# A change to a kernel

A Trainium2 kernel in raw Bass. Each change is traced through the code before it is run; then its result is given, and at the end why.

## The inputs

From the reference program:

~~~python
D_MODEL = 1024
BATCH = 1
SEQ = 256
DEPTH = 2
ATTN_WIDTH = D_MODEL // 2
HEAD_DIM = 64
N_ATTN_HEADS = ATTN_WIDTH // HEAD_DIM
DILATED_PATTERNS = ((128, 1), (512, 4), (2048, 16))
REL_BUCKETS = 32
REL_MAX_DISTANCE = 1024
SSM_WIDTH = D_MODEL - ATTN_WIDTH
SSM_GROUP = 16
SSM_GROUPS = SSM_WIDTH // SSM_GROUP
SSM_STATE = 64
STEP_MIN = 1e-3
STEP_MAX = 1e-1
PEER_HEADS = 8
PEER_KEYS = 128
PEER_EXPERTS = PEER_KEYS * PEER_KEYS
PEER_QUERY_DIM = 128
PEER_TOPK = 16
PEER_CHUNK = 128
EPS = 1e-6
NEG_INF = -1e30
kernel_name = "hybrid_dilated_attn_s5_peer_encoder"
_drawn_inputs = setup_inputs
def setup_inputs(seed: int = 0) -> dict:
    key = jax.random.key(seed)
    ks = jax.random.split(key, 24)
    f32 = jnp.float32
    def nrm(k, shape, scale):
        return jax.random.normal(k, shape, f32) * scale
    mix_in = 3 * ATTN_WIDTH + SSM_WIDTH
    ssm_shape = (DEPTH, 2, SSM_GROUPS, SSM_STATE)
    return {
        "x": nrm(ks[0], (BATCH, SEQ, D_MODEL), 1.0),
        "w_in": nrm(ks[1], (DEPTH, D_MODEL, mix_in), D_MODEL ** -0.5),
        "w_out": nrm(ks[2], (DEPTH, D_MODEL, D_MODEL), D_MODEL ** -0.5),
        "rel_bias": nrm(ks[3], (REL_BUCKETS, N_ATTN_HEADS), 0.5),
        "g_attn": 1.0 + nrm(ks[4], (DEPTH, ATTN_WIDTH), 0.05),
        "g_ssm": 1.0 + nrm(ks[5], (DEPTH, SSM_WIDTH), 0.05),
        "norm_mix": 1.0 + nrm(ks[6], (DEPTH, D_MODEL), 0.05),
        "norm_ffn": 1.0 + nrm(ks[7], (DEPTH, D_MODEL), 0.05),
        "lam_re": -0.5 + nrm(ks[8], ssm_shape, 0.01),
        "lam_im": math.pi * jnp.arange(SSM_STATE, dtype=f32) + nrm(ks[9], ssm_shape, 0.01),
        "log_step": jax.random.uniform(ks[10], (DEPTH, 2, SSM_GROUPS), f32,
                                       minval=math.log(STEP_MIN), maxval=math.log(STEP_MAX)),
        "b_re": nrm(ks[11], (DEPTH, 2, SSM_GROUPS, SSM_STATE, SSM_GROUP), (2 * SSM_GROUP) ** -0.5),
        "b_im": nrm(ks[12], (DEPTH, 2, SSM_GROUPS, SSM_STATE, SSM_GROUP), (2 * SSM_GROUP) ** -0.5),
        "c_re": nrm(ks[13], (DEPTH, 2, SSM_GROUPS, SSM_GROUP, SSM_STATE), (2 * SSM_STATE) ** -0.5),
        "c_im": nrm(ks[14], (DEPTH, 2, SSM_GROUPS, SSM_GROUP, SSM_STATE), (2 * SSM_STATE) ** -0.5),
        "d_skip": nrm(ks[15], (DEPTH, SSM_WIDTH), 1.0),
        "w_glu": nrm(ks[16], (DEPTH, SSM_WIDTH, 2 * SSM_WIDTH), SSM_WIDTH ** -0.5),
        "w_query": nrm(ks[17], (DEPTH, D_MODEL, PEER_HEADS * PEER_QUERY_DIM), D_MODEL ** -0.5),
        "sub_keys": nrm(ks[18], (DEPTH, 2, PEER_HEADS, PEER_KEYS, PEER_QUERY_DIM // 2),
                         (PEER_QUERY_DIM // 2) ** -0.5),
        "expert_u": nrm(ks[19], (DEPTH, PEER_EXPERTS, D_MODEL), D_MODEL ** -0.5),
        "expert_v": nrm(ks[20], (DEPTH, PEER_EXPERTS, D_MODEL), PEER_HEADS ** -0.5),
        "norm_final": 1.0 + nrm(ks[21], (D_MODEL,), 0.05),
    }
def setup_inputs(seed=0):
    import zlib
    import numpy as np
    out = dict(_drawn_inputs(seed))
    spreads = {}
    factors = {}
    for name, (base, spread) in spreads.items():
        noise = np.random.default_rng([zlib.crc32(name.encode()), seed]).standard_normal(out[name].shape)
        drawn = base * np.exp(spread * noise) if base else spread * noise
        out[name] = __import__('jax').numpy.asarray(drawn.astype(out[name].dtype))
    for name, factor in factors.items():
        out[name] = (out[name] * factor).astype(out[name].dtype)
    return out
~~~

## The kernel

This version passes the check below. Parts that the changes do not touch are left out, as marked.

~~~python
import concourse.bass as bass
from concourse import mybir
from contextlib import ExitStack
F32 = mybir.dt.float32
F32R = mybir.dt.float32r
U32 = mybir.dt.uint32
ALU = mybir.AluOpType
ACT = mybir.ActivationFunctionType
AX = mybir.AxisListType
P = 128
D = 1024
S = 256
DEPTH = 2
AW = 512
HD = 64
NH = 8
NQ = 4
DC = D // P
TT = S // P
NT = 8
PAIRS = NT // 2
PH = 8
PK = 128
TOPK = 16
EPS = 1e-6
ROUND = 12582912.0
GRID14 = 768.0
TWO_PI_A = 6.28125
TWO_PI_B = 0.0019353071795864769
INV_TWO_PI = 0.15915494309189535
TWO_PI_BELOW = 6.28318501
HALF_PI = 1.5707963267948966
LOWEST = -3.0e38
NCONST = 3 * P + 32
TOEP = 2 * S
HEAD_UPS = 6
EARLY = HEAD_UPS * PH
AHEAD = 8
# ... lines 39 to 49 left out
def encoder(nc, x, w_in, w_out, w_glu, w_query, keys, expert_u, expert_v, rel_bias, gains,
            norm_final, ssm_par, ssm_b, ssm_c, consts, bucket_rows, out):
    ctx = ExitStack()
    with ctx:
# ... lines 54 to 57 left out
        cst = sb("cst", [P, NCONST])
        ident, antiident, iota = cst[:, 0:P], cst[:, P:2 * P], cst[:, 2 * P:3 * P]
        steps_ab = cst[:, 3 * P:3 * P + 32]
        iota16 = cst[:, 2 * P:2 * P + TOPK]
# ... lines 62 to 64 left out
        eps_c, half_pi_c, one_c = tiny[:, 0:1], tiny[:, 1:2], tiny[:, 2:3]
# ... lines 66 to 73 left out
        v_raw_all = sb("v_raw", [P, 2 * D])
        v_raw = [v_raw_all[:, i * D:(i + 1) * D] for i in range(2)]
        u_all = v_raw_all[:, :].rearrange("p (q r t) -> p q r t", q=NQ, r=2)
        act_w = sb("act_w", [P, 2, S])
        c_more = sb("c_more", [P, 3, NT, 32])
        hot1 = [v_raw[b // 2][:, b % 2 * HOT * PK:(b % 2 + 1) * HOT * PK].rearrange("p (j n) -> p j n", j=HOT)
# ... lines 80 to 85 left out
        early_raw = [u_raw[i][:, :, :].rearrange("p k n -> p (k n)") for i in range(2)] + v_raw
        arena = sb("arena", [P, PK * S])
        gates = arena[:, :].rearrange("p (c t) -> p c t", t=S)
        at = [0]
        def take(words):
            at[0] += words
            assert at[0] <= PK * S
# ... lines 93 to 98 stand in the diff
        slots = take(4 * S)
        c_raw = slots[:, 0:NT * 2 * 32].rearrange("p (n r m) -> p n r m", n=NT, r=2)
# ... lines 101 to 107 stand in the diff
        big = at[0]
        tab = take(2 * NT * S).rearrange("p (s n t) -> p s n t", s=2, n=NT)
        turn_f = take(2 * 2 * S)
        turn = turn_f.rearrange("p (s r t) -> p s r t", s=2, r=2)
        turn2 = take(2 * 2 * S).rearrange("p (s r t) -> p s r t", s=2, r=2)
        drive = take(2 * 2 * S).rearrange("p (s r t) -> p s r t", s=2, r=2)
        state = take(2 * 2 * S).rearrange("p (s r t) -> p s r t", s=2, r=2)
        outc_a = take(2 * 2 * S).rearrange("p (s r t) -> p s r t", s=2, r=2)
        outs_a = take(2 * 2 * S).rearrange("p (s r t) -> p s r t", s=2, r=2)
# ... lines 117 to 122 left out
        b_f = take(NT * 2 * P)
        b_sb = b_f.rearrange("p (n r m) -> p n r m", n=NT, r=2)
        mixT = b_f.rearrange("p (k t) -> p k t", k=DC)
        c_sb0 = take(3 * NT * 32).rearrange("p (j n m) -> p j n m", j=3, n=NT)
# ... lines 127 to 139 stand in the diff
        hT = hT_f.rearrange("p (k t) -> p k t", k=DC)
        mixn = hT_f.rearrange("p (a n) -> p a n", a=TT)
        wq_slot = b_f.rearrange("p (s k n) -> p s k n", s=2, k=DC)
        at[0] = big + DC * D + TT * D + NT * 2 * P
        assert big + DC * D + TT * D >= EARLY * S
        key_slot = take(2 * P).rearrange("p (s n) -> p s n", s=2)
        def again(words):
            return take(words)
# ... lines 148 to 165 left out
        assert at[0] <= stat_end - 32
# ... lines 167 to 177 left out
        s_const = sem("s_const")
        s_memset = sem("s_memset")
# ... lines 180 to 186 left out
        s_par = sem("s_par")
# ... lines 188 to 194 left out
        s_p1 = sem("s_p1")
        s_p2 = sem("s_p2")
        s_p3 = sem("s_p3")
# ... lines 198 to 269 left out
        s_wt = sem("s_wt")
# ... lines 271 to 274 left out
        block = ctx.enter_context(nc.Block())
        def col(ap, i, n=1):
            return ap[:, bass.ds(i, n)]
        def over(ap, n):
# ... lines 279 to 287 stand in the diff
            overlap = bass.AP(toep_d, 0, [[1, P], [TOEP, NH], [1, 3 * P]])
            def load_u(l, c, s):
                sp.dma_start(u_raw[s][:, :, :], expert_u[bass.ds(l * PK + c, 1), :, :]
                             .rearrange("o p n -> (o p) n").rearrange("p (k n) -> p k n", k=DC)).then_inc(s_u_ld[s], 16)
            def load_v(l, c, dst, signal):
                sp.dma_start(dst, expert_v[bass.ds(l * PK + c, 1), :, :]
                             .rearrange("o p n -> (o p) n")).then_inc(signal, 16)
            def load_w(it, kind, n, signal):
                sp.dma_start(w_slot[:, kind:kind + n, :, :],
                             w_in[bass.ds(it, 1), :, kind * D:(kind + n) * D].rearrange("o p n -> (o p) n")
                             .rearrange("p (m k n) -> p m k n", m=n, k=DC)).then_inc(signal, 16)
            def load_c(it):
                sp.dma_start(c_raw, ssm_c[bass.ds(it, 1), :, :].rearrange("o p n -> (o p) n")
                             .rearrange("p (n r m) -> p n r m", n=NT, r=2)).then_inc(s_c_ld, 16)
            def load_b(it, half):
                sp.wait_ge(s_bu, NT * it + 4 + 4 * half)
                n = NT * P
                sp.dma_start(b_f[:, half * n:(half + 1) * n],
                             ssm_b[bass.ds(it, 1), :, half * n:(half + 1) * n].rearrange("o p n -> (o p) n"))\
                    .then_inc(s_b_ld[half], 16)
            def first_load(l, part):
                if part == 0:
                    load_w(l * NQ, 3, 1, s_w_u)
                elif part == 1:
                    load_w(l * NQ, 0, 2, s_w_qk)
                elif part == 2:
                    load_w(l * NQ, 2, 1, s_w_v)
                    load_c(l * NQ)
                else:
                    sp.dma_start(gain[:, :], gains[bass.ds(l, 1), :, :].rearrange("o p n -> (o p) n"))\
# ... lines 318 to 327 stand in the diff
                    sp.wait_ge(s_proj, 3 * it + 4)
                    load_w(it + 1, 3, 1, s_w_u)
                    load_b(it, 1)
# ... lines 331 to 340 left out
                sp.dma_start(w_glu_sb, w_glu[bass.ds(l, 1), :, :].rearrange("o p n -> (o p) n")
                             .rearrange("p (k n) -> p k n", k=4)).then_inc(s_wglu, 16)
                sp.wait_ge(s_y, 4 + (l + 1) * NT * NQ)
                sp.dma_start(w_out_sb, w_out[bass.ds(l, 1), :, :].rearrange("o p n -> (o p) n")
                             .rearrange("p (k n) -> p k n", k=DC)).then_inc(s_wout, 16)
                def first_u(k):
                    sp.dma_start(early_raw[k], expert_u[bass.ds(l * PK + k, 1), :, :]
# ... lines 348 to 353 left out
                def load_head(h, s):
                    ih = l * PH + h
                    sp.dma_start(wq_slot[:, s, :, :], w_query[bass.ds(ih, 1), :, :]
                                 .rearrange("o p n -> (o p) n").rearrange("p (k n) -> p k n", k=DC))\
                        .then_inc(s_wq[s], 16)
                    sp.dma_start(key_slot[:, s, :], keys[bass.ds(ih, 1), :, :]
# ... lines 360 to 363 left out
                def next_v(c, s):
                    sp.wait_ge(s_v_lo, l * PK + c - 1)
                    load_v(l, c, v_raw[s], s_v_ld[s])
                def early_v(c, k):
                    load_v(l, c, early_raw[k], s_vu_ld[k] if k < 2 else s_v_ld[k - 2])
                def early_u(c, k):
                    sp.dma_start(early_raw[k], expert_u[bass.ds(l * PK + c, 1), :, :]
# ... lines 371 to 381 left out
                with sp.Fori(0, PH // 2 - 1) as hp:
# ... lines 383 to 386 left out
                for c in range(EARLY, EARLY + AHEAD):
                    sp.wait_ge(s_u_lo, l * PK + c - (3 if c < EARLY + 2 else 1))
                    load_u(l, c, c % 2)
                for s in range(2):
                    sp.wait_ge(s_u_lo, l * PK + EARLY + AHEAD - 1 + s)
# ... lines 392 to 395 left out
                with sp.Fori(0, EARLY // 4 - 1) as i:
                    for k in range(4):
                        sp.wait_ge(s_v_lo, l * PK + i * 4 + k + 1)
                        early_v(i * 4 + k + 4, k)
                for s in range(2):
                    sp.wait_ge(s_v_lo, l * PK + EARLY - 3 + s)
# ... lines 402 to 414 stand in the diff
                        next_v(i * 2 + s + EARLY + 10, s)
                        next_u(i * 2 + s + EARLY + AHEAD + 10, s)
                for c in range(PK - AHEAD, PK):
                    next_v(c, c % 2)
            for part in range(4):
                first_load(0, part)
            with sp.Fori(0, DEPTH - 1) as l:
# ... lines 422 to 429 left out
        def _(pe):
            pe.wait_ge(s_const, 16)
# ... lines 432 to 441 left out
            with pe.Fori(0, DEPTH) as l:
# ... lines 443 to 469 left out
                def b_pair(q, p):
# ... lines 471 to 475 left out
                    pe.wait_ge(s_pp, it * NT + 2 * p + 2)
# ... lines 477 to 483 left out
                def c_pair(q, p):
# ... lines 485 to 488 left out
                    pe.wait_ge(s_outc, 2 + it * NT + 2 * p + 2)
                    pe.wait_ge(s_outs, 2 + it * NT + 2 * p + 2)
                    for j, (kind, part) in enumerate(((0, 0), (1, 1), (2, 0), (2, 1))):
                        for n in (2 * p, 2 * p + 1):
                            k, o = n % 4, n // 4 * S
                            src = (outc, outs, outs, outc)[j][n % 4]
                            m = pe.matmul(ps[32 * k:32 * k + 32, 7, o:o + S], c_sb[q % 2][:, kind, n, :],
                                          src[:, part, :], start=(j == 0), stop=(j == 3))
                            if j == 3:
                                m.then_inc(s_y, 1)
                def scores(q, head):
# ... lines 500 to 502 left out
                    for a in range(TT):
                        dst = ps[:, SCORE_BANK[head], a * S:(a + 1) * S]
                        pe.matmul(dst, antiident, bias[:, bass.ds(q * 2 + head, 1), P - a * P:P - a * P + S]
# ... lines 506 to 531 left out
                def attention(q, s, late):
                    if (s, late) == (0, True):
# ... lines 534 to 536 left out
                    if (s, late) == (1, False):
                        scores(q, 1)
                    if (s, late) == (2, False):
                        prob_transposes(q, 0)
                    if (s, late) == (2, True):
# ... lines 542 to 575 left out
                for a in range(TT):
                    for half in range(2):
                        for k in range(4):
                            m = pe.matmul(ps[:, 2 * a + half, :], yT[:, k, a * P:(a + 1) * P],
                                          w_glu_sb[:, k, half * AW:(half + 1) * AW],
# ... lines 581 to 617 left out
                def down(c, s, first=False, last=False):
                    n = l * PK + c
                    pe.wait_ge(s_v_lo, n + 1)
                    pe.wait_ge(s_wt, n + 1)
                    terms = ((0, 0), (0, 1), (1, 0))
                    for a in range(TT):
                        for j, (wp, vp) in enumerate(terms):
                            for half in range(2):
                                m = pe.matmul(ps[:, 2 * a + half, :], w_hl[s][:, wp, a * P:(a + 1) * P],
                                              v_hl[s][:, vp, half * 512:(half + 1) * 512],
                                              start=(first and j == 0), stop=(last and j == 2))
# ... lines 629 to 656 left out
                with pe.Fori(0, PH // 2 - 1) as hp:
# ... lines 658 to 672 left out
                for t in range(N_BATCH):
# ... lines 674 to 681 left out
                    if t % GAP_AHEAD == GAP_AHEAD - 3 and ahead < AHEAD:
# ... lines 683 to 686 left out
                assert ahead == AHEAD
                down(0, 0, first=True)
                down(1, 1)
                with pe.Fori(0, EARLY // 2 - 1) as i:
                    for s in range(2):
                        down(i * 2 + s + 2, s)
                with pe.Fori(0, (PK - EARLY) // 8 - 1) as i:
                    for j in range(8):
# ... lines 695 to 698 left out
                        up_ahead(c + AHEAD, j, early_hl[j % 2])
                for c in range(PK - AHEAD, PK):
                    down(c, c % 2, last=(c == PK - 1))
        @block.scalar
        def _(act):
            AHEAD_BANK = (6, 6, 7, 7, 4, 4, 5, 5)
            AHEAD_HALF = (0, 1, 0, 1, 0, 1, 0, 1)
            def fenced(func=ACT.Copy):
                act.activation(fence[0:1, 0:1], fence[0:1, 1:2], func)
# ... lines 708 to 718 stand in the diff
                table_of(ACT.Sqrt)
                act.wait_ge(s_layer, 1 + l)
                for a in range(TT):
                    act.wait_ge(s_xin, 16 * (a + 1))
                    squares(xs[:, a, :], D, a, turn_f)
# ... lines 724 to 738 stand in the diff
                    act.activation(tab[:, 1, tiles, :], tab[:, 0, tiles, :], ACT.Abs)
                    act.drain()
                    act.activation(tab[:, 0, tiles, :], tab[:, 0, tiles, :], ACT.Sin, scale=TWO_PI_BELOW)
                    act.activation(tab[:, 1, tiles, :], tab[:, 1, tiles, :], ACT.Sin, scale=-TWO_PI_BELOW,
                                   bias=half_pi_c).then_inc(s_tab, 1)
# ... lines 744 to 750 left out
                def copy_qk(q):
                    act.wait_ge(s_proj, 3 + 3 * (l * NQ + q) + 2)
                    act.activation(qT, ps[:, 0, 0:S], ACT.Copy, scale=HD ** -0.5)
# ... lines 754 to 759 left out
                def copy_c(q):
                    it = l * NQ + q
                    act.wait_ge(s_c_tmp, 1 + it + 1)
                    if q >= 2:
                        act.wait_ge(s_y, 4 + (it - 1) * NT)
                    act.activation(c_sb[q % 2][:, 0, :, :], c_tmp[:, 0, :, :], ACT.Copy)
                    act.activation(c_sb[q % 2][:, 1, :, :], c_tmp[:, 0, :, :], ACT.Copy, scale=-1.0)
                    act.activation(c_sb[q % 2][:, 2, :, :], c_tmp[:, 2, :, :], ACT.Copy).then_inc(s_c, 1)
                def exps(q, head):
                    act.wait_ge(s_max, (l * NQ + q) * 2 + head + 1)
                    for a in range(TT):
                        s = 2 * head + a
                        m = act.activation(probs[:, s, :], ps[:, SCORE_BANK[head], a * S:(a + 1) * S], ACT.Exp,
                                           bias=stat[:, 8 + s:9 + s], accum_out=stat[:, 12 + s:13 + s])
# ... lines 774 to 776 left out
                    act.activation(pT, ps[:, SCORE_BANK[head], :].rearrange("p (s a n) -> p s a n", s=2, a=TT), ACT.Copy)\
                        .then_inc(s_pT, 1)
                def gelu_y(q):
                    act.drain()
# ... lines 781 to 790 stand in the diff
                for q in range(NQ):
                    more = q + 1 < NQ
                    angles(q * PAIRS + 3)
                    if q:
                        gelu_y(q - 1)
                    if more:
# ... lines 797 to 799 left out
                    if more:
                        angles(q * PAIRS + 4)
                    copy_probs(q, 0)
                    if more:
                        angles(q * PAIRS + 5)
                        copy_qk(q + 1)
                    copy_probs(q, 1)
                    if more:
                        copy_c(q + 1)
                        angles(q * PAIRS + 6)
# ... lines 810 to 812 left out
                for a in range(TT):
                    squares(attn[:, a, :], AW, 16 + 2 * a, probs_f[:, a * AW:(a + 1) * AW])
                for a in range(TT):
                    act.wait_ge(s_glu, l * TT + a + 1)
                    act.activation(ssm[:, a, :], ps[:, 2 * a + 1, :], ACT.Sigmoid).then_inc(s_sig, 1)
                    table_of(ACT.Sqrt)
                    act.drain()
                    act.wait_ge(s_ssm, l * TT + a + 1)
                    squares(ssm[:, a, :], AW, 17 + 2 * a, probs_f[:, a * AW:(a + 1) * AW])
                    act.drain()
                    act.activation(stat[:, 20 + 2 * a:22 + 2 * a], stat[:, 16 + 2 * a:18 + 2 * a], ACT.Sqrt,
                                   bias=eps_c, scale=1.0 / AW).then_inc(s_rms, 1)
# ... lines 825 to 844 left out
                table_of(ACT.Sqrt)
                for a in range(TT):
                    act.wait_ge(s_x1, TT * l + a + 1)
                    squares(xs[:, a, :], D, a, probs_f)
                    act.drain()
                    act.activation(stat[:, 2 + a:3 + a], stat[:, a:a + 1], ACT.Sqrt, bias=eps_c,
                                   scale=1.0 / D).then_inc(s_rms, 1)
# ... lines 852 to 858 left out
                def gelu_early(c, s):
# ... lines 860 to 862 left out
                    act.activation(gates[:, bass.ds(c, 1), :].rearrange("p o t -> p (o t)"), ps[:, 4 + s, 0:S],
                                   ACT.Gelu).then_inc(s_gelu, 1)
                def gelu(c, j):
# ... lines 866 to 868 left out
                    act.wait_ge(s_wt, n - 1)
# ... lines 870 to 880 left out
                def head(h, s, following, nth, last=False):
                    for j in range(HEAD_UPS):
                        c, k = h * HEAD_UPS + j, s * HEAD_UPS + j
                        if not last or j < HEAD_UPS - 3:
# ... lines 885 to 896 left out
                with act.Fori(0, PH // 2 - 1) as hp:
# ... lines 898 to 900 left out
                head(PH - 1, 1, False, 3 * PH // 2 - 3, last=True)
                act.wait_ge(s_topd, l + 1)
                act.activation(sel[:, 2, :, :, :], sel[:, 2, :, :, :], ACT.Exp).then_inc(s_gexp, 1)
# ... lines 904 to 909 left out
                def hot_second(t):
# ... lines 911 to 913 left out
                    for j in range(HOT):
                        o = t * HOT + j
                        act.activation(apart[:, j, :], iota, ACT.Square, scale=-1.0, bias=sel_T[:, 1, o:o + 1])
                    act.drain()
                    act.activation(hot2[t % 3], apart[:, :, :], ACT.Relu, scale=-1.0, bias=one_c)\
# ... lines 919 to 931 left out
                act.wait_ge(s_u_mm, 2 + l * PK + EARLY + AHEAD)
                with act.Fori(0, EARLY // 4) as i:
# ... lines 934 to 938 left out
                def late(i, j, ups):
                    c = i * 8 + j + EARLY
                    if j % 2 == 0:
                        gelu(c, j)
                        gelu(c + 1, j + 1)
                    high_v(c, j % 2, v_raw[j % 2], s_v_ld[j % 2], l * V_LD + EARLY_LD + i * 4 + j // 2 + 1)
# ... lines 945 to 953 stand in the diff
            act.wait_ge(s_layer, 1 + DEPTH)
            for a in range(TT):
                if a:
# ... lines 957 to 959 left out
            act.activation(stat[:, 2:4], stat[:, 0:2], ACT.Sqrt, bias=eps_c, scale=1.0 / D).then_inc(s_rms, 1)
        @block.vector
        def _(dve):
# ... lines 963 to 966 left out
            dve.memset(half_pi_c, HALF_PI).then_inc(s_memset, 1)
# ... lines 968 to 974 left out
            dve.sem_inc(s_bu, NT)
            for counter in (s_layer, s_c, s_c_tmp, s_qk_sb, s_v_sb, s_attn, s_pT, s_pv, s_ysum, s_yT,
                            s_ptr, s_sc, s_sc_sb, s_sc_used):
# ... lines 978 to 983 stand in the diff
                    dve.reciprocal(stat[:, 4 + a:5 + a], stat[:, 2 + a:3 + a])
                    dve.drain()
                    dve.tensor_scalar(xn[:, a, :], xs[:, a, :], stat[:, 4 + a:5 + a], None, ALU.mult)\
                        .then_inc(s_xn, 1)
                def gained(dst, a, g, transposed, count, done):
                    for j in range(2):
                        dve.wait_ge(transposed, count + 2 * a + j + 1)
                        tt(dst[:, 4 * j:4 * j + 4, a * P:(a + 1) * P],
                           ps[:, 2 * a + j, :].rearrange("p (c t) -> p c t", c=4),
                           g[:, 4 * j:4 * j + 4].unsqueeze(2).broadcast_to([P, 4, P]), ALU.mult).then_inc(done, 1)
                for a in range(TT):
                    normed(a, 6 * l + a + 1)
# ... lines 996 to 1037 stand in the diff
                    some = angle[:, q * NT + 2 * p:q * NT + 2 * p + 2, :]
                    shape = [P, 2, 16, 16]
                    a_part = some[:, :, 0:16].unsqueeze(3).broadcast_to(shape)
                    b_part = some[:, :, 16:32].unsqueeze(2).broadcast_to(shape)
                    dve.drain()
                    if q:
                        done = 2 + l * NQ * NT + 2 * (g - PAIRS + 1)
                        dve.wait_ge(s_outc, done)
                        dve.wait_ge(s_outs, done)
                    tt(tab[:, 0, tiles, :].rearrange("p n (a b) -> p n a b", a=16), a_part, b_part, ALU.add)
                    dve.drain()
                    dve.tensor_scalar(tab[:, 1, tiles, :], tab[:, 0, tiles, :], ROUND, ROUND, ALU.add, ALU.subtract)
                    dve.drain()
                    tt(tab[:, 0, tiles, :], tab[:, 0, tiles, :], tab[:, 1, tiles, :], ALU.subtract)\
                        .then_inc(s_turns, 1)
                def two(j, n):
                    return over(tab[:, j, n % NT, :], 2)
                def turn_in(q, n):
                    s, it = n % 2, l * NQ + q
                    if s == 0:
                        dve.wait_ge(s_tab, it * PAIRS + n // 2 + 1)
                    dve.wait_ge(s_bu, NT + it * NT + n + 1)
                    dve.wait_ge(s_drive, it * NT + n + 1)
                    src = ps[:, 5 + s, :].rearrange("p (r t) -> p r t", r=2)
                    tt(turn[:, s, :, :], src, two(1, n), ALU.mult)
                    tt(turn2[:, s, :, :], src, two(0, n), ALU.mult).then_inc(s_pp, 1)
                def scan(q, n):
                    s, it = n % 2, l * NQ + q
                    dve.wait_ge(s_drive, 2 + it * NT + n + 1)
                    dve.wait_ge(s_outc, it * NT + n + 1)
                    dve.wait_ge(s_outs, it * NT + n + 1)
                    r_all = ps[:, MAG_BANK, q * NT + n:q * NT + n + 1].broadcast_to([P, S])
                    for r in range(2):
                        dve.tensor_tensor_scan(state[:, s, r, :], r_all, drive[:, s, r, :], 0.0,
                                               ALU.mult, ALU.add).then_inc(s_state, 1)
# ... lines 1073 to 1077 left out
                def attn_out(q):
# ... lines 1079 to 1081 left out
                    for s in range(4):
                        m = dve.tensor_scalar(attn[:, s % 2, (q * 2 + s // 2) * HD:(q * 2 + s // 2 + 1) * HD],
# ... lines 1084 to 1086 left out
                def y_sum(q):
                    it = l * NQ + q
                    dve.wait_ge(s_y, 4 + (it + 1) * NT)
                    dve.scalar_tensor_tensor(ysum[:, 0, :], u_all[:, q, 0, :], d_skip[:, q:q + 1], ps[:, 7, 0:S],
                                             ALU.mult, ALU.add)
                    dve.drain()
                    dve.wait_ge(s_yT, 1 + it)
# ... lines 1094 to 1103 stand in the diff
                tt(re, mag, cos, ALU.mult)
                tt(im, mag, sin, ALU.mult)
                tt(den, lr, lr, ALU.mult)
                tt(tmp, li, li, ALU.mult)
                dve.drain()
                dve.tensor_scalar(re, re, -1.0, None, ALU.add)
                tt(den, den, tmp, ALU.add)
                dve.drain()
                dve.reciprocal(den, den)
                tt(f_re, re, lr, ALU.mult)
                tt(tmp, im, li, ALU.mult)
                dve.drain()
                tt(f_re, f_re, tmp, ALU.add)
                tt(f_im, im, lr, ALU.mult)
                dve.drain()
                tt(tmp, re, li, ALU.mult)
                dve.drain()
                tt(f_im, f_im, tmp, ALU.subtract)
                tt(f_re, f_re, den, ALU.mult)
                dve.drain()
                tt(f_im, f_im, den, ALU.mult)
# ... lines 1125 to 1132 stand in the diff
                        for j in range(2):
                            turn_in((g + 1) // PAIRS, (g + 1) % PAIRS * 2 + j)
                    if q and s == 0:
                        attn_out(q - 1)
# ... lines 1137 to 1144 left out
                    if g + 3 < NQ * PAIRS:
                        block_turns(g + 3)
                attn_out(NQ - 1)
                y_sum(NQ - 1)
                def gated_mix(a):
# ... lines 1150 to 1155 left out
                    dve.tensor_scalar(mixn[:, a, 0:AW], attn[:, a, :], stat[:, r:r + 1], None, ALU.mult)
                    dve.tensor_scalar(mixn[:, a, AW:D], ssm[:, a, :], stat[:, r + 1:r + 2], None, ALU.mult)\
                        .then_inc(s_mixn, 1)
                def add_x(a, half):
                    dve.wait_ge(s_wo, 4 * l + 2 * a + half + 1)
                    o = xs[:, a, half * 512:(half + 1) * 512]
                    m = tt(o, o, ps[:, 4 + 2 * a + half, :], ALU.add)
                    if half:
                        m.then_inc(s_x1, 1)
                def low_h(a):
                    dve.wait_ge(s_hhi, TT * l + a + 1)
                    cols = slice(a * P, (a + 1) * P)
                    tt(h_hl[:, 1, :, cols], hT[:, :, cols], h_hl[:, 0, :, cols].bitcast(F32), ALU.subtract)\
# ... lines 1169 to 1197 left out
                with dve.Fori(0, PH) as h:
# ... lines 1199 to 1207 left out
                    tt(cand, t16[:, 0, :, :].unsqueeze(3).broadcast_to([P, TT, 16, 16]),
                       t16[:, 1, :, :].unsqueeze(2).broadcast_to([P, TT, 16, 16]), ALU.add)
# ... lines 1210 to 1216 left out
                    tt(sel[:, 2, :, bass.ds(h, 1), :].rearrange("p a o j -> p a (o j)"), top,
                       top[:, :, 0:1].broadcast_to([P, TT, TOPK]), ALU.subtract)
# ... lines 1219 to 1221 left out
                    tt(pick_r, rank_f.unsqueeze(2).broadcast_to([P, 4 * TOPK, TOPK]), over(iota16, 4 * TOPK), ALU.is_equal)
                    dve.drain()
                    for b in range(2):
                        tt(pick[:, b, :, :, :], pick[:, b, :, :, :],
                           i16[:, b, :, :].unsqueeze(2).broadcast_to([P, TT, TOPK, TOPK]), ALU.mult)
                    dve.drain()
                    for b in range(2):
                        dve.tensor_reduce(sel[:, b, :, bass.ds(h, 1), :].rearrange("p a o j -> p a (o j)"),
                                          pick[:, b, :, :, :], AX.X, ALU.add)
# ... lines 1231 to 1233 left out
                dve.tensor_reduce(gsum, sel[:, 2, :, :, :], AX.X, ALU.add)
# ... lines 1235 to 1237 left out
                tt(sel[:, 2, :, :, :], sel[:, 2, :, :, :], gsum.unsqueeze(3).broadcast_to([P, TT, PH, TOPK]),
                   ALU.mult).then_inc(s_sel, 1)
                def hot_rows(t):
                    b = t % BATCHES
                    dve.wait_ge(s_hot_free, l * N_BATCH + t + 1)
                    tt(hot1[b], ps[:, 3, iota_ps_cols].unsqueeze(1).broadcast_to([P, HOT, PK]),
                       sel_T[:, 0, t * HOT:(t + 1) * HOT].unsqueeze(2).broadcast_to([P, HOT, PK]),
                       ALU.is_equal).then_inc(s_hot1, 1)
                    if t % 2 == 0:
                        dve.wait_ge(s_hot_free, l * N_BATCH + t + 2)
                        tt(hot2[t % 3], ps[:, 3, iota_ps_cols].unsqueeze(1).broadcast_to([P, HOT, PK]),
                           sel_T[:, 1, t * HOT:(t + 1) * HOT].unsqueeze(2).broadcast_to([P, HOT, PK]),
                           ALU.is_equal).then_inc(s_hot2[0], 1)
                def low_ahead(j):
                    dve.wait_ge(s_u_hi, l * PK + EARLY + j + 1)
                    dve.wait_ge(s_u_lo, l * PK + EARLY + j)
                    tt(early_hl[j % 4][:, 1, :, :], u_raw[j % 2][:, :, :], early_hl[j % 4][:, 0, :, :].bitcast(F32),
                       ALU.subtract).then_inc(s_u_lo, 1)
# ... lines 1256 to 1271 left out
                def low_v(c, s, raw):
                    dve.wait_ge(s_v_hi, l * PK + c + 1)
                    tt(v_hl[s][:, 1, :], raw, v_hl[s][:, 0, :].bitcast(F32), ALU.subtract)\
                        .then_inc(s_v_lo, 1)
                def low_u(c, s):
                    dve.wait_ge(s_u_hi, l * PK + c + 1)
                    tt(u_hl[s][:, 1, :, :], u_raw[s][:, :, :], u_hl[s][:, 0, :, :].bitcast(F32), ALU.subtract)\
                        .then_inc(s_u_lo, 1)
                def weights_early(c, s):
                    dve.wait_ge(s_v_mm, 2 + l * PK + c - 1)
                    g = gates[:, bass.ds(c, 1), :].rearrange("p o t -> p (o t)")
                    dve.tensor_scalar(w_hl[s][:, 0, :], g, 1.0, None, ALU.mult)
                    dve.drain()
                    tt(w_hl[s][:, 1, :], g, w_hl[s][:, 0, :].bitcast(F32), ALU.subtract).then_inc(s_wt, 1)
                def weights(c, s):
                    n = l * PK + c
                    dve.wait_ge(s_gelu, 2 + n + 1)
                    dve.wait_ge(s_v_mm, 2 + n - 1)
                    g = gates[:, bass.ds(c, 1), :].rearrange("p o t -> p (o t)")
                    tt(w_hl[s][:, 0, :], act_w[:, s, :], g, ALU.mult)
                    tt(act_w[:, s, :], act_w[:, s, :], g, ALU.mult)
                    dve.drain()
                    tt(w_hl[s][:, 1, :], act_w[:, s, :], w_hl[s][:, 0, :].bitcast(F32), ALU.subtract)\
                        .then_inc(s_wt, 1)
                dve.drain()
                with dve.Fori(0, EARLY // 4) as i:
                    for k in range(4):
                        weights_early(i * 4 + k, k % 2)
# ... lines 1300 to 1311 stand in the diff
                dve.wait_ge(s_v_mm, 2 + (l + 1) * PK)
                dve.wait_ge(s_xback, 16 * (l + 1))
                for a in range(TT):
                    for half in range(2):
                        o = xs[:, a, half * 512:(half + 1) * 512]
                        m = tt(o, o, ps[:, 2 * a + half, :], ALU.add)
# ... lines 1318 to 1327 left out
        def _(pool):
            def tt(o, a, b, op):
                return pool.tensor_tensor(o, a, b, op)
            def low_early(l, c, k):
                pool.wait_ge(s_u_hi, l * PK + c + 1)
                tt(early_hl[k][:, 1, :, :], early_raw[k].rearrange("p (k n) -> p k n", k=DC),
                   early_hl[k][:, 0, :, :].bitcast(F32), ALU.subtract).then_inc(s_u_lo, 1)
            def low_ahead(l, j):
                pool.wait_ge(s_u_hi, l * PK + EARLY + j + 1)
                tt(early_hl[j % 4][:, 1, :, :], u_raw[j % 2][:, :, :],
                   early_hl[j % 4][:, 0, :, :].bitcast(F32), ALU.subtract).then_inc(s_u_lo, 1)
            with pool.Fori(0, DEPTH) as l:
                def c_terms(q):
                    it = l * NQ + q
                    def f(i):
                        return sm[:, i, q * NT:(q + 1) * NT].unsqueeze(2).broadcast_to([P, NT, 32])
# ... lines 1344 to 1348 left out
                    tt(fence[:, 3:4], fence[:, 4:5], fence[:, 4:5], ALU.add)
# ... lines 1350 to 1354 left out
                    tt(c_tmp[:, 0, :, :], c_tmp[:, 0, :, :], c_tmp[:, 1, :, :], ALU.subtract)
                    tt(c_tmp[:, 2, :, :], c_tmp[:, 2, :, :], c_tmp[:, 3, :, :], ALU.add).then_inc(s_c_tmp, 1)
                def drives(q, n):
                    s, it = n % 2, l * NQ + q
                    pool.wait_ge(s_pp, 2 + it * NT + n + 1)
                    pool.wait_ge(s_state, 2 * (it * NT + n) + 2)
                    tt(drive[:, s, 0, :], turn[:, s, 0, :], turn2[:, s, 1, :], ALU.add)
                    tt(drive[:, s, 1, :], turn[:, s, 1, :], turn2[:, s, 0, :], ALU.subtract).then_inc(s_drive, 1)
                def turn_out(q, n):
                    it = l * NQ + q
                    pool.wait_ge(s_state, 4 + 2 * (it * NT + n + 1))
                    pool.wait_ge(s_y, it * NT + n + 1)
                    for dst, j, done in ((outc, 1, s_outc), (outs, 0, s_outs)):
                        tt(dst[n % 4], state[:, n % 2, :, :], over(tab[:, j, n, :], 2), ALU.mult).then_inc(done, 1)
# ... lines 1369 to 1379 left out
                with pool.Fori(0, EARLY_LD) as i:
# ... lines 1381 to 1385 left out
                for t in range(N_BATCH):
                    pool.wait_ge(s_hot1, l * N_BATCH + t + 1)
                    tt(hot1[t % BATCHES], hot1[t % BATCHES], sel_T[:, 2, t * HOT:(t + 1) * HOT].unsqueeze(2)
                       .broadcast_to([P, HOT, PK]), ALU.mult).then_inc(s_gated, 1)
def kernel(x, w_in, w_out, rel_bias, g_attn, g_ssm, norm_mix, norm_ffn, lam_re, lam_im, log_step,
# ... lines 1391 to 1412 left out
    steps = np.broadcast_to(np.asarray(log_step)[..., None], (L, 2, 32, 64))
# ... lines 1414 to 1423 left out
    a_b = a_b.reshape(L * NQ, P, NT * 2 * P)
    a_c = a_c.reshape(L * NQ, P, NT * 2 * 32)
# ... lines 1426 to 1454 left out
~~~

## The check

Each version is built for the chip and then run in the instruction-level simulator with its race detector on. The run must end, and the outputs must be finite and agree with the reference within bounds. A version can fail by a data race, a semaphore race, a deadlock, NaN or inf, wrong values, a read of memory that it has not written, or a refusal by the build. The simulator fills memory that was never written with NaN and refuses most reads of bytes that still belong to an earlier tile.

## Change 1, to the kernel above

~~~diff
--- before.py
+++ after.py
@@ -93,6 +93,10 @@
             return arena[:, at[0] - words:at[0]]
         xs_f = take(TT * D)
         xs = xs_f.rearrange("p (a n) -> p a n", a=TT)
+        angle = take(NQ * NT * 32).rearrange("p (n j) -> p n j", j=32)
+        par = take(3 * 32).rearrange("p (k n) -> p k n", k=3)
+        sm = take(24 * 32).rearrange("p (k n) -> p k n", k=24)
+        PAR_READ = -(-at[0] // S)
         w_slot_f = take(DC * 512)
         w_slot = w_slot_f.rearrange("p (m k n) -> p m k n", k=DC, m=4)
         w_glu_sb = w_slot_f.rearrange("p (k n) -> p k n", k=4)
@@ -101,7 +105,10 @@
         qT, kT = (slots[:, i * S:(i + 1) * S] for i in (2, 3))
         ssm = slots.rearrange("p (a n) -> p a n", a=TT)
         v_sb = take(TT * P).rearrange("p (a n) -> p a n", a=TT)
-        attn = take(TT * AW).rearrange("p (a n) -> p a n", a=TT)
+        attn_f = take(TT * AW)
+        attn = attn_f.rearrange("p (a n) -> p a n", a=TT)
+        angle_t = attn_f.rearrange("p (n j) -> p n j", j=32)
+        BIAS_AT = -(-at[0] // S)
         bias_f = take(NH * 3 * P)
         FIRST_READ = -(-at[0] // S)
         bias = bias_f.rearrange("p (h n) -> p h n", h=NH)
@@ -127,13 +134,9 @@
         probs_f = take(4 * S)
         probs = probs_f.rearrange("p (s t) -> p s t", s=4)
         c_tmp = take(4 * NT * 32).rearrange("p (j n m) -> p j n m", j=4, n=NT)
-        angle_t = probs_f.rearrange("p (n j) -> p n j", j=32)
         pT = take(2 * S).rearrange("p (s a t) -> p s a t", s=2, a=TT)
         yT = take(4 * S).rearrange("p (k t) -> p k t", k=4)
         ysum = take(2 * S).rearrange("p (s t) -> p s t", s=2)
-        angle = take(NQ * NT * 32).rearrange("p (n j) -> p n j", j=32)
-        par = take(3 * 32).rearrange("p (k n) -> p k n", k=3)
-        sm = take(24 * 32).rearrange("p (k n) -> p k n", k=24)
         stat = take(32)
         stat_end = at[0]
         hT_f = take(DC * S)
@@ -279,9 +282,10 @@
             return ap.unsqueeze(1).broadcast_to([ap.shape[0], n, ap.shape[1]])
         @block.sync
         def _(sp):
+            sp.dma_start(par, ssm_par[0:1, :, :, :].rearrange("o p k n -> (o p) k n")).then_inc(s_par, 16)
+            sp.dma_start(cst[:, :], consts).then_inc(s_const, 16)
             for a in range(TT):
                 sp.dma_start(xs[:, a, :], x[a * P:(a + 1) * P, :]).then_inc(s_xin, 16)
-            sp.dma_start(cst[:, :], consts).then_inc(s_const, 16)
             sp.wait_ge(s_relones, 1)
             sp.dma_start(rel_sb[0:32, :], rel_bias).then_inc(s_rel, 16)
             sp.dma_start(rows_sb, bucket_rows).then_inc(s_rel, 16)
@@ -318,10 +322,11 @@
                         .then_inc(s_gain, 16)
                     sp.wait_ge(s_toep_d, 16)
                     sp.dma_start(bias, overlap).then_inc(s_bias, 16)
+            def load_par(l):
+                sp.dma_start(par, ssm_par[bass.ds(l, 1), :, :, :].rearrange("o p k n -> (o p) k n"))\
+                    .then_inc(s_par, 16)
             def layer(l, more):
                 sp.wait_ge(s_layer, 1 + l)
-                sp.dma_start(par, ssm_par[bass.ds(l, 1), :, :, :].rearrange("o p k n -> (o p) k n"))\
-                    .then_inc(s_par, 16)
                 with sp.Fori(0, NQ - 1) as q:
                     it = l * NQ + q
                     load_b(it, 0)
@@ -402,13 +407,17 @@
                     load_u(l, EARLY + AHEAD + s, s)
                 for s in range(2):
                     next_v(EARLY + s, s)
+                sp.wait_ge(s_wt, l * PK + PAR_READ)
+                load_par(l + 1 if more else l)
                 for j in range(8):
                     next_v(EARLY + j + 2, j % 2)
                     next_u(EARLY + AHEAD + j + 2, j % 2)
                     if j == 0:
-                        sp.wait_ge(s_wt, l * PK + FIRST_READ)
+                        sp.wait_ge(s_wt, l * PK + BIAS_AT)
                         sp.dma_start(xs_f, x_d.ap()).then_inc(s_xback, 16)
                     elif more and j < 5:
+                        if j == 4:
+                            sp.wait_ge(s_wt, l * PK + FIRST_READ)
                         first_load(l + 1, j - 1)
                 with sp.Fori(0, (PK - EARLY - AHEAD - 10) // 2) as i:
                     for s in range(2):
@@ -708,11 +717,24 @@
             def table_of(func):
                 act.drain()
                 act.activation(fence[0:1, 0:1], fence[0:1, 1:2], func)
+            def step_sizes(l):
+                act.wait_ge(s_par, 16 * (l + 1))
+                act.activation(sm[:, 0, :], par[:, 2, :], ACT.Exp).then_inc(s_p1, 1)
+            def step_powers(l):
+                act.wait_ge(s_p2, l + 1)
+                act.activation(sm[:, 3, :], sm[:, 2, :], ACT.Exp)
+                act.activation(sm[:, 9, :], sm[:, 7, :], ACT.Sin, scale=TWO_PI_BELOW)
+                act.activation(sm[:, 8, :], sm[:, 7, :], ACT.Abs)
+                act.drain()
+                act.activation(sm[:, 10, :], sm[:, 8, :], ACT.Sin, scale=-TWO_PI_BELOW, bias=half_pi_c)\
+                    .then_inc(s_p3, 1)
+            act.wait_ge(s_memset, 1)
+            step_sizes(0)
+            step_powers(0)
             act.wait_ge(s_toep_mm, 1)
             act.activation(toep_sb, ps[0:NH, 0, :], ACT.Copy).then_inc(s_toep_sb, 1)
             act.wait_ge(s_toep_sb, 1)
             act.dma_start(toep_d.ap(), toep_sb).then_inc(s_toep_d, 16)
-            act.wait_ge(s_memset, 1)
             def squares(src, n, j, scratch):
                 return act.activation(scratch[:, 0:n], src, ACT.Square, accum_out=stat[:, j:j + 1])
             with act.Fori(0, DEPTH) as l:
@@ -724,15 +746,7 @@
                     act.drain()
                     act.activation(stat[:, 2 + a:3 + a], stat[:, a:a + 1], ACT.Sqrt, bias=eps_c,
                                    scale=1.0 / D).then_inc(s_rms, 1)
-                act.wait_ge(s_par, 16 * (l + 1))
-                act.activation(sm[:, 0, :], par[:, 2, :], ACT.Exp).then_inc(s_p1, 1)
-                act.wait_ge(s_p2, l + 1)
-                act.activation(sm[:, 3, :], sm[:, 2, :], ACT.Exp)
-                act.activation(sm[:, 9, :], sm[:, 7, :], ACT.Sin, scale=TWO_PI_BELOW)
-                act.activation(sm[:, 8, :], sm[:, 7, :], ACT.Abs)
-                act.drain()
-                act.activation(sm[:, 10, :], sm[:, 8, :], ACT.Sin, scale=-TWO_PI_BELOW, bias=half_pi_c)\
-                    .then_inc(s_p3, 1)
+                table_of(ACT.Sin)
                 def angles(g):
                     tiles = slice(g % PAIRS * 2, g % PAIRS * 2 + 2)
                     act.wait_ge(s_turns, l * NQ * PAIRS + g + 1)
@@ -781,10 +795,10 @@
                     act.wait_ge(s_ysum, 1 + l * NQ + q + 1)
                     fenced(ACT.Gelu)
                     act.activation(yT[:, q, :], ysum[:, 1, :], ACT.Gelu).then_inc(s_yT, 1)
+                angles(0)
                 copy_u(0)
+                angles(1)
                 copy_qk(0)
-                angles(0)
-                angles(1)
                 copy_v(0)
                 angles(2)
                 copy_c(0)
@@ -945,9 +959,16 @@
                     if ups:
                         high_u(c + AHEAD, j % 2, i * 4 + j // 2 + EARLY_LD + AHEAD // 2)
                 last = (PK - EARLY) // 8 - 1
-                with act.Fori(0, last) as i:
+                for j in range(8):
+                    late(0, j, True)
+                    if j == 0:
+                        act.wait_ge(s_wt, l * PK + PAR_READ)
+                        step_sizes(l + 1)
+                    if j == 3:
+                        step_powers(l + 1)
+                with act.Fori(0, last - 1) as i:
                     for j in range(8):
-                        late(i, j, True)
+                        late(i + 1, j, True)
                 for j in range(8):
                     late(last, j, False)
             table_of(ACT.Sqrt)
@@ -978,6 +999,53 @@
                 dve.sem_inc(counter, 1)
             def tt(o, a, b, op):
                 return dve.tensor_tensor(o, a, b, op)
+            lr, li, step = par[:, 0, :], par[:, 1, :], sm[:, 0, :]
+            theta, sig, mag, turns, whole, phi = (sm[:, i, :] for i in (1, 2, 3, 4, 5, 7))
+            n_all = NQ * NT
+            def wide(i):
+                return sm[:, i, :].unsqueeze(2).broadcast_to([P, n_all, 32])
+            ab = over(steps_ab, n_all)
+            def step_angles(l):
+                dve.wait_ge(s_p1, l + 1)
+                tt(theta, li, step, ALU.mult)
+                tt(sig, lr, step, ALU.mult)
+                dve.drain()
+                dve.tensor_scalar(turns, theta, INV_TWO_PI, None, ALU.mult)
+                dve.drain()
+                dve.tensor_scalar(whole, turns, ROUND, ROUND, ALU.add, ALU.subtract)
+                dve.drain()
+                dve.scalar_tensor_tensor(theta, whole, -TWO_PI_A, theta, ALU.mult, ALU.add)
+                dve.drain()
+                dve.scalar_tensor_tensor(theta, whole, -TWO_PI_B, theta, ALU.mult, ALU.add)
+                dve.drain()
+                dve.tensor_scalar(sm[:, 6, :], theta, INV_TWO_PI, None, ALU.mult)
+                dve.drain()
+                dve.tensor_scalar(sm[:, 6, :], sm[:, 6, :], 0.5, -0.5, ALU.min, ALU.max)
+                dve.drain()
+                dve.tensor_copy(phi, sm[:, 6, :]).then_inc(s_p2, 1)
+            def fine_angles(part):
+                if part == 0:
+                    dve.drain()
+                    dve.tensor_scalar(sm[:, 11, :], sm[:, 6, :], GRID14, GRID14, ALU.add, ALU.subtract)
+                    dve.drain()
+                    tt(sm[:, 12, :], sm[:, 6, :], sm[:, 11, :], ALU.subtract)
+                    dve.drain()
+                    tt(angle, wide(11), ab, ALU.mult)
+                if part == 1:
+                    dve.drain()
+                    dve.tensor_scalar(angle_t, angle, ROUND, ROUND, ALU.add, ALU.subtract)
+                    dve.drain()
+                    tt(angle, angle, angle_t, ALU.subtract)
+                if part == 2:
+                    dve.drain()
+                    tt(angle_t, wide(12), ab, ALU.mult)
+                if part == 3:
+                    dve.drain()
+                    tt(angle, angle, angle_t, ALU.add)
+            dve.wait_ge(s_const, 16)
+            step_angles(0)
+            for part in range(4):
+                fine_angles(part)
             with dve.Fori(0, DEPTH) as l:
                 def normed(a, count):
                     dve.wait_ge(s_rms, count)
@@ -996,42 +1064,6 @@
                 dve.wait_ge(s_gain, 16 * (l + 1))
                 for a in range(TT):
                     gained(hT, a, g_mix, s_tr, 8 * l, s_hT)
-                lr, li, step = par[:, 0, :], par[:, 1, :], sm[:, 0, :]
-                theta, sig, mag, turns, whole, phi = (sm[:, i, :] for i in (1, 2, 3, 4, 5, 7))
-                dve.wait_ge(s_p1, l + 1)
-                tt(theta, li, step, ALU.mult)
-                tt(sig, lr, step, ALU.mult)
-                dve.drain()
-                dve.tensor_scalar(turns, theta, INV_TWO_PI, None, ALU.mult)
-                dve.drain()
-                dve.tensor_scalar(whole, turns, ROUND, ROUND, ALU.add, ALU.subtract)
-                dve.drain()
-                dve.scalar_tensor_tensor(theta, whole, -TWO_PI_A, theta, ALU.mult, ALU.add)
-                dve.drain()
-                dve.scalar_tensor_tensor(theta, whole, -TWO_PI_B, theta, ALU.mult, ALU.add)
-                dve.drain()
-                dve.tensor_scalar(sm[:, 6, :], theta, INV_TWO_PI, None, ALU.mult)
-                dve.drain()
-                dve.tensor_scalar(sm[:, 6, :], sm[:, 6, :], 0.5, -0.5, ALU.min, ALU.max)
-                dve.drain()
-                dve.tensor_copy(phi, sm[:, 6, :]).then_inc(s_p2, 1)
-                dve.tensor_scalar(sm[:, 11, :], sm[:, 6, :], GRID14, GRID14, ALU.add, ALU.subtract)
-                dve.drain()
-                dve.tensor_tensor(sm[:, 12, :], sm[:, 6, :], sm[:, 11, :], ALU.subtract)
-                dve.drain()
-                n_all = NQ * NT
-                def wide(i):
-                    return sm[:, i, :].unsqueeze(2).broadcast_to([P, n_all, 32])
-                ab = over(steps_ab, n_all)
-                tt(angle, wide(11), ab, ALU.mult)
-                dve.drain()
-                dve.tensor_scalar(angle_t, angle, ROUND, ROUND, ALU.add, ALU.subtract)
-                dve.drain()
-                tt(angle, angle, angle_t, ALU.subtract)
-                dve.drain()
-                tt(angle_t, wide(12), ab, ALU.mult)
-                dve.drain()
-                tt(angle, angle, angle_t, ALU.add)
                 def block_turns(g):
                     q, p = divmod(g, PAIRS)
                     tiles = slice(2 * p, 2 * p + 2)
@@ -1094,10 +1126,13 @@
                     tt(ysum[:, 1, :], ysum[:, 0, :], ps[:, 7, S:2 * S][:, ::-1], ALU.add).then_inc(s_ysum, 1)
                 dve.wait_ge(s_tr, 8 * l + 4)
                 dve.memset(fence[:, 2:3], 0.0)
-                for g in range(3):
-                    block_turns(g)
+                block_turns(0)
+                block_turns(1)
                 dve.wait_ge(s_p3, l + 1)
                 dve.tensor_copy(ps[:, MAG_BANK, 0:n_all], mag)
+                turn_in(0, 0)
+                turn_in(0, 1)
+                block_turns(2)
                 sin, cos = sm[:, 9, :], sm[:, 10, :]
                 re, im, den, tmp = (sm[:, i, :] for i in (13, 14, 15, 16))
                 f_re, f_im, nf_re, nf_im = (sm[:, i, :] for i in (17, 18, 19, 20))
@@ -1125,8 +1160,6 @@
                 dve.tensor_scalar(nf_re, f_re, -1.0, None, ALU.mult)
                 dve.drain()
                 dve.tensor_scalar(nf_im, f_im, -1.0, None, ALU.mult).then_inc(s_coef, 1)
-                turn_in(0, 0)
-                turn_in(0, 1)
                 for g in range(NQ * PAIRS):
                     q, s = divmod(g, PAIRS)
                     if g + 1 < NQ * PAIRS:
@@ -1300,12 +1333,20 @@
                         low_v(i * 4 + k, k % 2, early_raw[k])
                 dve.wait_ge(s_gates, 4 + (l + 1) * N_BATCH)
                 dve.memset(fence[:, 2:3], 0.0)
-                with dve.Fori(0, (PK - EARLY) // 8 - 1) as i:
+                def late(i, j):
+                    c = i * 8 + j + EARLY
+                    weights(c, j % 2)
+                    low_v(c, j % 2, v_raw[j % 2])
+                    low_u(c + AHEAD, j % 2)
+                for j in range(8):
+                    late(0, j)
+                    if j == 1:
+                        step_angles(l + 1)
+                    if j in (2, 3, 4, 5):
+                        fine_angles(j - 2)
+                with dve.Fori(0, (PK - EARLY) // 8 - 2) as i:
                     for j in range(8):
-                        c = i * 8 + j + EARLY
-                        weights(c, j % 2)
-                        low_v(c, j % 2, v_raw[j % 2])
-                        low_u(c + AHEAD, j % 2)
+                        late(i + 1, j)
                 for c in range(PK - AHEAD, PK):
                     weights(c, c % 2)
                     low_v(c, c % 2, v_raw[c % 2])
~~~

### Trace

1. The diff in order.
 - Layout: `angle`, `par`, `sm` move to just after `xs`; `PAR_READ` and `BIAS_AT` are new, and `FIRST_READ` grows. `angle_t` now aliases `attn_f` instead of `probs_f`.
 - SP: the first `par` and `cst` loads go ahead of `xs`. `load_par` leaves the head of the layer for the late expert phase. The bias load waits on `FIRST_READ`, the `xs` reload on `BIAS_AT`.
 - ACT: `step_sizes` and `step_powers` run once before the loop, then after late j=0 and j=3. `angles(0)` moves ahead of `copy_u(0)`.
 - DVE: `step_angles` and `fine_angles` run before the loop, then inside a peeled late pass. `turn_in(0, 0)` and `turn_in(0, 1)` move ahead of `block_turns(2)` and the coefficient code.

2. Arena words (a gate chunk is 256 words).
 - `xs` 0–2048, `angle` to 3072, `par` to 3168, `sm` to 3936. `PAR_READ` = 16.
 - `w_slot` to 8032, `slots` to 9056, `v_sb` to 9312, `attn` to 10336. `BIAS_AT` = 41.
 - `bias` to 13408. `FIRST_READ` = 53, and `big` = 13408 (formerly 11520).
 - The printed takes continue: eight arrays to 23648, `b_f` 25696, `c_sb0` 26464, `probs` 27488, `c_tmp` 28512, `pT` 29024, `yT` 30048, `ysum` 30560, `stat` 30592, `hT_f` 32640, within 32768. The sum is unchanged, since the pieces only moved.

3. Does the region restarted at `at[0] = big + DC*D + TT*D + NT*2*P` still fit? It starts 1888 words later, at 25696, and `key_slot` takes it to 25952. `assert at[0] <= stat_end - 32` leaves 4608 words for the `again` takes, against 6496 before. Those takes are left out, so this total cannot be formed. It stays an open build risk. The other assertion, 23648 >= 12288, holds.

4. Is `par` or `sm` written over gates still to be read? `par` and `sm` lie in chunks 12–15. SP waits `s_wt >= l*PK + 16` before `load_par`, and ACT waits the same count before `step_sizes`. `s_wt` rises on the third operation of `weights_early`, after the gate reads. DVE itself writes `angle` (chunks 8–11) and `angle_t` (chunks 36–40) only after its own early reads. These overwrites are ordered.

5. `bias` covers chunks 40–52, beyond EARLY = 48. Can the bias DMA land before `weights(52)` reads? At j=4 SP waits `l*PK + 53`, reached only when `weights(52)` has finished. The loads at j=1 to 3 end below word 9056, inside the 41 chunks waited for at j=0.

6. Can that SP wait deadlock? At j=4 SP has just passed `next_v(54, 0)`, which waits `s_v_lo >= l*PK + 53`, meaning `low_v(52)`. DVE runs `low_v(52)` after `weights(52)`, so `s_wt` is already 53. The wait adds nothing that can block.

7. The ACT and DVE cycle in the peeled pass, l=0. ACT finishes j=0, waits `s_par >= 32` (the initial load plus `load_par(1)`, already issued), and raises `s_p1` to 2. DVE after j=1 waits `s_p1 >= 2`, then raises `s_p2` to 2. ACT waits that after j=3.
 DVE needs only ACT's j=0 and j=1 work, `high_u(57)` included, to reach its point. ACT's `gelu(51)` waits `s_wt >= 50`, from `weights(49)`, which precedes `step_angles` on DVE. No cycle forms.

8. Last layer, l=1: `load_par(l)` reloads a valid row, so `s_par` reaches 48, the value `step_sizes(2)` waits for. The results are finite and unused. Each earlier `par` DMA was waited for before the next is issued, so no `s_par` wait can be met by mixed increments.

9. Trip counts. DVE: peeled chunks 48–55, then `Fori(0, 8)` with i+1 from 1 to 8 gives 56–119, then 120–127. ACT: `last` = 9, peeled 0, loop 1–8, then 9. No chunk is missed or repeated.

10. Startup. ACT waits `s_memset`, then `s_par`, then raises `s_p1`. DVE waits `s_const` before using `steps_ab`. SP issues both loads before its `s_relones` wait. ACT reaches the `toep` copy only after `s_p2`. The printed DVE lines ahead of `step_angles(0)` wait on nothing from that copy; lines 968–974 are left out. `half_pi_c` is read after the `s_memset` wait.

11. Do the new values survive until use? From late layer l into layer l+1, apart from the writers of `angle`, `par` and `sm` themselves, the printed writers of the low arena are those of `xs` (0–2048) and those from word 3936 upward. `angle`, `par` and `sm` lie between them. `attn` is written next by `attn_out`, after `angle_t` is dead.
 In the head phase `gelu_early` overwrites chunks 8–15. The pool's last `sm` reads precede `s_c_tmp`, which ACT's `copy_c` waits for. DVE's reads precede `s_x1`, which ACT also waits for.

12. Same-engine hazards. The Trainium skill says that DVE read-after-write needs protection despite program order. `fine_angles` opens each part with `dve.drain()` and drains between its dependent operations. `block_turns` drains before it reads `angle`. `step_powers` drains between Abs and the second Sin. The shared fence operand of `table_of(ACT.Sin)` is the one already used for Sqrt.

13. The reordered mixer start. `turn_in(0, 0)` waits for `s_tab` (ACT `angles(0)`, fed by `block_turns(0)`), for `s_bu >= 9 + it*8`, and for `s_drive`, whose count of 2 + it*8 suffices for n=0 and n=1. ACT's `angles(1)` needs `block_turns(1)`, already issued.
 Could `b_pair(0, 0)` depend on `s_coef`? Coefficients feed `c_terms`, then `copy_c`, then `c_pair`; the drive product uses `b_sb`. PE lines around `b_pair` are left out, but printed dependencies show no return path. ACT's `copy_c(0)` comes after the ACT work that `turn_in` needs.

14. PSUM: the Trainium skill makes simultaneous access by two engines to one bank and quadrant an error. The write to `MAG_BANK` no longer follows a fresh ACT exchange. However, `normed` waits `s_rms` from ACT in this layer, and DVE still waits `s_tr >= 8*l + 4`. The old `s_p3` exchange carried no PE ordering that this loses. `turn_f`, ACT's scratch for `squares`, is also released by `s_rms` before `turn_in` writes `turn`.

15. Weighing. No printed line gives a race, a deadlock or a changed value; the arithmetic is the same sequence moved earlier. The riskiest new access is the bias DMA over chunks 48–52, closed by `sp.wait_ge(s_wt, l * PK + FIRST_READ)` with 53. The remaining doubts are the unseen `again` total and the unseen PE order. The forecast is that the version passes; a build refusal over space is the likeliest alternative.

Verdict before the run: it passes the check (chance of passing: 77 in 100).

### Result

The version passed the check. It also gave the right result on a Trainium2 chip.

## Why change 1 passed

A near version deadlocked:

~~~text
DeadlockException: Deadlock detected!
simulate(): machine quiescent with 6 timeline(s) still parked — deadlock:
  Core 0: DVE waits for ACT, ACT waits for SP, SP waits for DVE.
  The program has branches, so an instruction said to be still to come may never run.
  Core 0: DVE is stuck at I-7942 (TensorTensor, kernel.py:998): s_v_hi (Sem193) is 51 and must be >= 52. ACT I-5751 (Activation, kernel.py:869) adds 1 on each pass of its loop, and ACT is stuck in that loop at I-5837; 27 more instructions would add to it.
[cut]
~~~

From that version to this one:

~~~diff
--- before.py
+++ after.py
@@ -109,4 +109,5 @@
         attn = attn_f.rearrange("p (a n) -> p a n", a=TT)
         angle_t = attn_f.rearrange("p (n j) -> p n j", j=32)
+        BIAS_AT = -(-at[0] // S)
         bias_f = take(NH * 3 * P)
         FIRST_READ = -(-at[0] // S)
@@ -413,7 +414,9 @@
                     next_u(EARLY + AHEAD + j + 2, j % 2)
                     if j == 0:
-                        sp.wait_ge(s_wt, l * PK + FIRST_READ)
+                        sp.wait_ge(s_wt, l * PK + BIAS_AT)
                         sp.dma_start(xs_f, x_d.ap()).then_inc(s_xback, 16)
                     elif more and j < 5:
+                        if j == 4:
+                            sp.wait_ge(s_wt, l * PK + FIRST_READ)
                         first_load(l + 1, j - 1)
                 with sp.Fori(0, (PK - EARLY - AHEAD - 10) // 2) as i:
~~~

The place that could most easily break is the `xs` reload at `j == 0`. Moving `angle`, `par` and `sm` (1888 words) below `bias` raises `FIRST_READ` from 45 (11520/256) to 53 (13408/256, rounded up).

In the near version SP waits there for `FIRST_READ`, that is for `weights(52)`. By then `next_v` has issued only up to chunk 50; chunk 51 is issued at `j == 1`, behind that wait. DVE runs `weights(51)`, bringing `s_wt` to 52, then `low_v(51)`, which waits `s_v_hi` >= 52. ACT cannot raise it without chunk 51. The message agrees: `s_v_hi` "is 51 and must be >= 52", with DVE waiting for ACT, ACT for SP, SP for DVE.

`sp.wait_ge(s_wt, l * PK + BIAS_AT)` asks for 41. `next_v(50, 0)` has already required `s_v_lo` >= 49, so `weights(48)` is done and `s_wt` is at least 49. The 53 moves to `j == 4`, where `next_v(54, 0)` has required `s_v_lo` >= 53 and so `weights(52)`. It still guards the `bias` bytes, chunks 40–52.

The rule comes from the code and the message: a queue's wait must not need work fed by loads later on that queue.

The trace in hindsight. The forecast was right. Step 6 decided it for the `j == 4` wait. The `j == 0` wait was never tested for a cycle, though the near version broke there; step 15 named the bias overwrite as the riskiest access instead.

Step 2 is false in "eight arrays to 23648": seven printed takes (`tab`, `turn_f`, `turn2`, `drive`, `state`, `outc_a`, `outs_a`) reach 23648 from 13408. The endpoint is right.

Step 3's open space doubt is settled by the build, and the result settles step 13's doubt about PE order for the checked run. Steps 2, 3, 10, 13 and 14 rest partly on left-out lines: other takes, the DVE start, `b_pair`, and the value of `MAG_BANK`.

To carry over. When a buffer move raises a chunk count that a load queue waits for, recount at each wait whether the consumer can reach that count using only the loads already issued on that queue. If it cannot, split the wait by the buffer each load overwrites.
